# A change to a kernel

A Trainium2 kernel in raw Bass. Each change is traced through the code before it is run; then its result is given, and at the end why.

## The inputs

From the reference program:

~~~python
D_MODEL = 1024
BATCH = 1
SEQ = 256
DEPTH = 2
PLE_DIM = 256
MLA_HEADS = 8
MLA_NOPE = 64
MLA_ROPE = 32
MLA_V = 64
MLA_QK = MLA_NOPE + MLA_ROPE
MLA_Q_LORA = 384
MLA_KV_LORA = 128
ROPE_THETA = 10000.0
Q_BLOCK = 128
FNET_GROUPS = 4
GQA_Q_HEADS = 8
GQA_KV_HEADS = 2
GQA_GROUP = GQA_Q_HEADS // GQA_KV_HEADS
GQA_HEAD_DIM = 64
WINDOW = 128
WIN_BLOCK = 128
FFN_DIM = -(-8 * D_MODEL // (3 * 256)) * 256
RMS_EPS = 1e-6
IN_SPLITS = (MLA_Q_LORA, MLA_KV_LORA, MLA_ROPE,
             GQA_Q_HEADS * GQA_HEAD_DIM, GQA_KV_HEADS * GQA_HEAD_DIM, GQA_KV_HEADS * GQA_HEAD_DIM,
             D_MODEL, D_MODEL, D_MODEL)
IN_COLS = sum(IN_SPLITS)
N_HEADS = 16
HEAD_DIM = 64
ATTN_DIM = N_HEADS * HEAD_DIM
ROT_DIM = HEAD_DIM // 4
ROPE_THETA_2 = 500000.0
D_FF = 2816
FFN_RESIDUAL_WEIGHT = 0.5
N_A_LAYERS = DEPTH // 2
N_B_LAYERS = DEPTH - N_A_LAYERS
DILATION_PAIRS = ((128, 1), (512, 4), (2048, 16))
MOBA_BLOCK = 256
MOBA_TOPK = 3
MOBA_Q_CHUNK = 32
def setup_inputs(seed=0):
    out = dict(first_inputs(seed))
    for name, value in second_inputs(seed + 1).items():
        if name != "x":
            out[name + "_2"] = value
    return out
def setup_inputs(seed=0):
    import zlib
    import numpy as np
    out = dict(_drawn_inputs(seed))
    spreads = {}
    factors = {'mla_q_norm': 3.635,
     'gqa_sink': 5.743,
     'ffn1_norm_2': 8.0,
     'mix_norm_2': 8.0,
     'ffn2_norm_2': 8.0,
     'kv_norm_2': 8.0,
     'final_norm_2': 2.727}
    for name, (base, spread) in spreads.items():
        noise = np.random.default_rng([zlib.crc32(name.encode()), seed]).standard_normal(out[name].shape)
        drawn = base * np.exp(spread * noise) if base else spread * noise
        out[name] = __import__('jax').numpy.asarray(drawn.astype(out[name].dtype))
    for name, factor in factors.items():
        out[name] = (out[name] * factor).astype(out[name].dtype)
    return out
~~~

## The kernel

This version passes the check below. Parts that the changes do not touch are left out, as marked.

~~~python
import math
from collections import namedtuple
from contextlib import ExitStack
import numpy as np
import concourse.bass as bass
from concourse import mybir
P = 128
S = 256
T = S // P
D = 1024
DT = D // P
DEPTH = 2
# ... lines 13 to 19 left out
G_HD, G_KV = 64, 2
THETA1 = 10000.0
FGROUPS = 4
FW = D // FGROUPS
# ... lines 24 to 34 left out
SLOTS = 3
UW = 2048
NYQ = FW // 2
FCOLS = FW + 2
# ... lines 39 to 47 left out
U_Z, U_UQ, U_UKV, U_DFT = 0, 6, 8, 9
# ... lines 49 to 56 left out
HF_Z, HF_UQ, HF_UKV, HF_F, HF_GB, HF_BB, HF_GA, HF_BA, HF_GC, HF_BC, HF_OUT, HF_PROJ, HF_DOWN, HF_PG = (
# ... lines 58 to 74 left out
CLASSES = {
# ... lines 76 to 86 left out
PER_LAYER = dict(
    landed=32 * UNITS1 // SLOTS, hi=UNITS1, lo=UNITS1,
    half_done=len(HALF1), turn_done=len(TURN1), score_done=2 * H1, gu_done=2 * NCH, pair_done=H1,
    half_hi=3 * FGROUPS, mirror_hi=FGROUPS, mirror_lo=FGROUPS, turn_hi=TURN_HI1.count("1"), pair_hi=H1,
# ... lines 91 to 101 left out
def unit_ends():
# ... lines 103 to 108 left out
    def wide(units, hf):
# ... lines 110 to 119 left out
    one += [("half_done", HF_F + 3 * FGROUPS)]
    for c in range(4):
        one += [*plain(1), ("half_done", HF_GB + 2 * c + 2)]
    for units, hf in ((4, HF_GA), (2, HF_BA), (4, HF_GC), (2, HF_BC),
                      (4, HF_OUT), (1, HF_PROJ)):
        one += wide(units, hf)
    one += ffn(0, HF_DOWN) + wide(4, HF_PG)
    assert len(one) == UNITS1
    per_layer, used = used, 0
    def values(hf):
        return [*wide(2, hf), *wide(2, hf + 2)]
    two = ffn(0, 0) + wide(4, 2) + wide(4, 4) + values(6) + wide(4, 10)
    two += ffn(2 * NCH, 12) + wide(4, 14) + ffn(4 * NCH, 16)
    two += wide(4, 18) + values(20) + wide(4, 24) + ffn(6 * NCH, 26)
    return one, two, per_layer
ENDS1, ENDS2, PER_LAYER["used"] = unit_ends()
class Ready:
    def __init__(self, before=None, amid=None, rest=None, seam=False, rows_first=(), in_parts=None, part_there=None):
        self.before = before or (lambda t, kt: None)
        self.amid = amid or (lambda t, kt: None)
        self.rest = rest or (lambda t, kt: None)
# ... lines 141 to 146 left out
class Place:
# ... lines 148 to 150 left out
    def at(self, name, n):
        key = {"landed": "landed", "gain_in": "gain_in"}.get(name.rstrip("0123456789"), name)
        per = PER_LAYER[key]
        if self.layer is None:
            v = DEPTH * per + n
        elif n >= 0:
            v = self.layer * per + n
        else:
            assert DEPTH == 2
            v = self.layer * (per + n)
        if self.chunk is not None:
            v = v + self.chunk * PER_CHUNK[key]
        return v if key in BY_DMA else v + BASE
    def read(self, cls, k):
        one, two = CLASSES[cls]
        if self.layer is None and k >= 0:
            return two[k], f"{cls}_read_{two[k]}", two[: k + 1].count(two[k])
# ... lines 168 to 182 left out
def two_blocks(nc, A, out):
    ctx = ExitStack()
    with ctx:
# ... lines 186 to 195 left out
        both = sb("act", [P, DT, 2, S], F32R)
# ... lines 197 to 225 left out
        with block1:
# ... lines 227 to 230 left out
            four_hi = b1("four_hi", [P, DT, S], F32R)
            xg = under("xg", [P, T, D])
            four_lo = b1("four_lo", [P, DT, S], F32R)
# ... lines 234 to 240 left out
            fa_hi = b1("fa_hi", [P, T, 2 * FW], F32R)
            fa_lo = b1("fa_lo", [P, T, 2 * FW], F32R)
# ... lines 243 to 261 left out
            o2_lo = b2("o2_lo", [P, DT, S], F32R)
        ps = ctx.enter_context(nc.psum_tensor("ps", [P, 8, 512], F32))
        hq = h[:, 0:T * H1 * QK].rearrange("p (t h c) -> p t h c", t=T, h=H1)
        ht = h[:, :].rearrange("p (t n) -> p t n", t=T)
        junk = prob[:, :, :, :].rearrange("p a t n -> p (a t n)")
        flat_alibi = alibi[:, :, :, :].rearrange("p a t n -> p (a t n)")
        late_products = 4 * T * (H1 // 2) * (ROPE // 2)
        dist_at = alibi[:, :, :, :].rearrange("p a t n -> p (a t n)")
# ... lines 270 to 275 stand in the diff
                    flat[:, 2 * S:4 * S].rearrange("p (j n) -> p j n", j=CH // P))
        sems = {}
        def sem(name):
            if name not in sems:
                sems[name] = ctx.enter_context(nc.semaphore(name))
            return sems[name]
        counted = [sem(name) for name in PER_LAYER if name not in BY_DMA]
        landed = [sem(f"landed{s}") for s in range(SLOTS)]
# ... lines 284 to 286 left out
        s_parts = sem("parts")
# ... lines 288 to 301 left out
        def u_view(buf, u, kts, cols):
            return buf[:, u % SLOTS, 0:kts * cols].rearrange("p (k n) -> p k n", k=kts)
        def unit_words(u):
# ... lines 305 to 309 left out
            return {U_UKV: 1024, U_DFT: 2 * 3 * FCOLS}.get(u, UW)
        @blk.sync
        def _(sp):
            w = Place()
            def load(u, parts):
                sp.wait_ge(sem("lo"), w.at("lo", u - SLOTS + 1))
                assert len(parts) == 2
                for dst, src in parts:
# ... lines 318 to 321 left out
            def wide(u, name, li, k0, n0=0):
                v = u_view(raw, u, 2, D)
                load(u, [(v[:, k:k + 1, :], block(name, li, k0 + k, 1, n0, D)) for k in range(2)])
            def ffn_units(u, names, li):
                wg, wu, wd = names
                def gu(u, k0, n0):
                    v = raw[:, u % SLOTS, :].rearrange("p (k g n) -> p k g n", k=4, g=2)
                    parts = []
                    for g, name in enumerate((wg, wu)):
                        src = A[name][bass.ds(li, 1), k0 * P:(k0 + 4) * P, bass.ds(n0, CH)]
                        parts.append((v[:, :, g, :], src.rearrange("a (k p) n -> p (a k) n", p=P)))
                    load(u, parts)
                def down(u, row0):
                    v = u_view(raw, u, 2, D)
                    parts = []
                    for k in range(2):
                        src = A[wd][bass.ds(li, 1), bass.ds(row0 + k * P, P), :]
                        parts.append((v[:, k, :], src.rearrange("a p n -> p (a n)")))
                    load(u, parts)
# ... lines 341 to 357 left out
            with sp.Fori(0, DEPTH) as li:
# ... lines 359 to 371 left out
                v = u_view(raw, U_DFT, 2, 3 * FCOLS)
                load(U_DFT, [(v[:, k, :], A["dft"][k * P:(k + 1) * P, :]) for k in range(2)])
# ... lines 374 to 379 left out
                for u0, g0, br, name, tiles in ((U_GATE_A, 0, U_BR_A, "w_branch_a", 4),
                                                (U_GATE_C, 2, U_BR_C, "w_branch_c", 4)):
                    for j in range(4):
                        wide(u0 + j, "w_in", li, 2 * j, Z_SMALL + g0 * D)
                    for j in range(tiles // 2):
                        wide(br + j, name, li, 2 * j)
                for j in range(4):
                    wide(U_OUT + j, "w_out", li, 2 * j)
                wide(U_PROJ, "w_ple_proj", li, 0)
                ffn_units(U_FFN, ("w_ffn_gate", "w_ffn_up", "w_ffn_down"), li)
                for j in range(4):
                    wide(U_PGATE + j, "w_ple_gate", li, 2 * j)
# ... lines 392 to 397 left out
            for n in range(2):
                for j in range(4):
                    wide(u + j, "a_w_qkv_2", 0, 2 * j, n * D)
# ... lines 401 to 406 left out
            for j in range(4):
                wide(u + j, "a_w_o_2", 0, 2 * j)
# ... lines 409 to 419 left out
            for j in range(4):
                wide(u + j, "b_w_q_2", 0, 2 * j)
# ... lines 422 to 425 left out
            for j in range(4):
                wide(u + 8 + j, "b_w_o_2", 0, 2 * j)
# ... lines 428 to 436 left out
        def _(pe):
# ... lines 438 to 451 left out
            def product(parts, start, stop, weights_lo=None, amid=None, rows_lo=None, rows_first=False, half=None):
                def by_lo_weights(last_pass):
                    if weights_lo is not None:
                        weights_lo()
                    for i, (outs, hi, lo, whs, wls) in enumerate(parts):
                        if amid is not None:
                            amid(i)
                        for o, a in zip(outs, wls):
                            last = nc.tensor.matmul(o, hi, a, start=False,
                                                    stop=last_pass and stop and i == len(parts) - 1)
                    return last
                def by_lo_rows(last_pass):
                    if rows_lo is not None:
                        rows_lo()
                    for i, (outs, hi, lo, whs, wls) in enumerate(parts):
                        for o, a in zip(outs, whs):
                            last = nc.tensor.matmul(o, lo, a, start=False,
                                                    stop=last_pass and stop and i == len(parts) - 1)
                    return last
                for i, (outs, hi, lo, whs, wls) in enumerate(parts):
                    if half is not None and 2 * i == len(parts):
                        half()
                    for o, a in zip(outs, whs):
                        nc.tensor.matmul(o, hi, a, start=start and i == 0, stop=False)
                if rows_first:
                    by_lo_rows(False)
                    return by_lo_weights(True)
                by_lo_weights(False)
                return by_lo_rows(True)
# ... lines 481 to 509 left out
            def rows(k, name, n, src=None, ahead=AHEAD_TWO, first_turned=False, rows_first=(), in_parts=None,
# ... lines 511 to 535 left out
                def rest(t, kt):
                    if kt % 4 == 0:
                        was_read("turn", k + 2 * t + kt // 4)
# ... lines 539 to 559 left out
            def ffn(u, gu, tn, hf, ready, between=None, by_columns=False):
# ... lines 561 to 640 left out
                def down(u, c, tiles=range(T), between=None):
# ... lines 642 to 647 left out
                    for t in tiles:
# ... lines 649 to 654 left out
                        last = product([(outs, hi[:, k, t * P:(t + 1) * P], lo[:, k, t * P:(t + 1) * P],
                                         [vh[:, k, n * 512:(n + 1) * 512] for n in range(2)],
                                         [vl[:, k, n * 512:(n + 1) * 512] for n in range(2)]) for k in range(2)],
                                       start, stop, rows_lo=between)
# ... lines 659 to 688 left out
            def head(i, sc, tn, q, k, v, causal):
# ... lines 690 to 720 left out
                def output(kt):
                    c0 = kt * P if causal else 0
                    o = ps[VD * odd:VD * (odd + 1), 3 if causal else 5 + 2 * (pair % 2), c0:S]
                    return nc.tensor.matmul(o, v[:, kt], probT[:, sc % 2, kt, c0:S],
# ... lines 725 to 740 left out
                last.then_inc(sem("pair_done"), 1)
# ... lines 742 to 779 left out
            def layer1():
# ... lines 781 to 814 left out
                for j in range(2):
# ... lines 816 to 818 left out
                    for t in range(T):
# ... lines 820 to 822 left out
                        last = product([([ps[:, 4 + 2 * t, 0:cols]], co_hi[:, k, t * P:(t + 1) * P],
# ... lines 824 to 836 left out
                for t in range(T):
                    free_before("half", HF_UKV + t)
                    last = product([([ps[:, 4 + 2 * t + n, :] for n in range(2)],
# ... lines 840 to 843 left out
                dh, dl = u_view(whi, U_DFT, 2, 3 * FCOLS), u_view(wlo, U_DFT, 2, 3 * FCOLS)
                def over_width(g, between=None):
                    for t in range(T):
                        if t == 1 and between is not None:
                            between()
                        hf = HF_F + 3 * g + t
                        free_before("half", hf)
                        last = product([([ps[:, 4 + 2 * (hf % 2), 0:FCOLS]], act_hi[:, 2 * g + k, t * P:(t + 1) * P],
                                         act_lo[:, 2 * g + k, t * P:(t + 1) * P],
                                         [dh[:, k, 0:FCOLS]], [dl[:, k, 0:FCOLS]]) for k in range(2)], True, True)
                        last.then_inc(sem("half_done"), 1)
                def over_tokens(g):
                    hf = HF_F + 3 * g + 2
                    free_before("half", hf)
                    pe.wait_ge(sem("half_hi"), w.at("half_hi", 3 * g + T))
                    def width_lo_there():
                        for t in range(T):
                            was_read("half", HF_F + 3 * g + t)
                    bank = ps[:, 4 + 2 * (hf % 2), :]
# ... lines 863 to 875 stand in the diff
                pe.wait_ge(sem("q_ready"), w.at("q_ready", 2))
                for e in range(4):
                    g, t = e // 2, e % 2
                    turn(TN_Q + e, lambda j: hq[:, t, 4 * g + j, :], 4, QK, e)
                pe.wait_ge(sem("k_ready"), w.at("k_ready", 1))
                was_read("half", HF_UKV + 1)
                pe.wait_ge(sem("kv_late"), w.at("kv_late", 1))
# ... lines 883 to 889 left out
                for i in range(H1):
                    heads.append(head(i, i, TN_HEAD + i, halves2(qT[0:QK, i, :]), kT[0:QK, i, :],
                                      v1[:, :, i, :], False))
                for i in range(H1):
                    n, odd = i // (H1 // G_KV), i % 2
                    part = slice(G_HD * odd, G_HD * (odd + 1))
                    heads.append(head(i, H1 + i, TN_HEAD + H1 + i, halves2(qcT[part, i // 2, :]),
                                      kcT[part, 0 if n == odd else 1, :],
                                      vc[:, :, n * G_HD:(n + 1) * G_HD], False))
                def half_job(i, hi, lo, tiles=range(T)):
# ... lines 900 to 902 left out
                    for t in tiles:
# ... lines 904 to 906 left out
                        last = product([([ps[:, 4 + 2 * t, :]], hi[:, 4 * j + k, t * P:(t + 1) * P],
# ... lines 908 to 917 left out
                for g in range(1, FGROUPS):
                    others += [lambda g=g: over_width(g), lambda g=g: over_tokens(g)]
                others += [lambda i=i: half_job(i, act_hi, act_lo) for i in range(4)]
                branch = [lambda i=i: half_job(i, four_hi, four_lo) for i in range(4, 7)]
                branch += [lambda t=t: half_job(7, four_hi, four_lo, (t,)) for t in range(T)]
                def first_branch():
                    was_read("half", HF_F + 3 * FGROUPS - 1)
# ... lines 925 to 948 left out
                for t in range(T):
                    if t == 1:
                        was_read("half", HF_OUT)
                    last = product([([ps[:, 4 * t + n, :] for n in range(2)],
# ... lines 953 to 1010 left out
            def beside(steps, ready=None):
# ... lines 1012 to 1016 left out
                return Ready(first.before, amid, first.rest, first.seam)
            def heads_here(sc):
                nonlocal tn
                heads = []
                for i in range(H2):
                    part = slice(HD2 * (i % 2), HD2 * (i % 2 + 1))
                    heads.append(head(i, sc + i, tn + i, halves2(qT2[part, i // 2, :]), kT2[part, i // 2, :],
# ... lines 1024 to 1026 left out
            def value_block(c, j, t, hi, lo, steps=None):
# ... lines 1028 to 1036 left out
                last = product([([ps[:, 4 + 2 * t, :]], hi[:, 4 * j + k, t * P:(t + 1) * P],
# ... lines 1038 to 1127 left out
        def scale_of(w, n):
            c = stat_of(w, n)
            return stat[:, c, 1:2]
# ... lines 1131 to 1133 left out
        def _(act):
            w = Place()
            done = [0]
            def split(n, halves=False, ended=False):
                for _ in range(n):
# ... lines 1139 to 1148 left out
                    if in_two:
                        nc.scalar.activation(whi[:, u % SLOTS, 0:half], raw[:, u % SLOTS, 0:half], ACT.Copy)\
                            .then_inc(s_split_half if ended else sem("first_hi"), 1)
                    nc.scalar.activation(whi[:, u % SLOTS, half:words], raw[:, u % SLOTS, half:words], ACT.Copy)\
                        .then_inc(sem("hi"), 1)
                    done[0] += 1
            def turned_hi(k, dst, n=4, bank=None):
                act.wait_ge(sem("turn_done"), w.at("turn_done", k + 1))
                bank = 2 + k % 2 if bank is None else bank
                nc.scalar.activation(dst, ps[:, bank, 0:n * P].rearrange("p (j c) -> p j c", j=n),
                                     ACT.Copy).then_inc(sem("turn_hi"), 1)
            def turned_copy(k, dst, n=4, rows=P, bank=None):
                act.wait_ge(sem("turn_done"), w.at("turn_done", k + 1))
                bank = 2 + k % 2 if bank is None else bank
                nc.scalar.activation(dst, ps[0:rows, bank, 0:n * P].rearrange("p (j c) -> p j c", j=n),
                                     ACT.Copy).then_inc(sem("turn_read_a"), 1)
# ... lines 1165 to 1170 left out
            def half_bank(hf, banks=1):
                return ps[:, 4 + 2 * (hf % 2):4 + 2 * (hf % 2) + banks, :].rearrange("p b n -> p (b n)")
            def square(n, src, scale=None):
                words = src.shape[-1]
                act.wait_ge(sem("squared"), w.at("squared", n))
                nc.scalar.activation(junk[:, 0:words], src, ACT.Square, scale=scale or float(words) ** -0.5,
# ... lines 1177 to 1180 left out
            def ffn(gu, tn, norm, between=None):
                nth = gu // (2 * NCH)
                scale_row, _, up_sum = scale_places(w)
                def silu(gu, t):
                    act.wait_ge(sem("gu_done"), w.at("gu_done", gu + t + 1))
                    nc.scalar.activation(hid[:, t, :], ps[:, t, 0:CH], ACT.Silu, scale=scale_of(w, norm + t))\
# ... lines 1187 to 1190 left out
                def columns_hi(n):
                    act.wait_ge(sem("times"), w.at("times", nth * 2 * COLUMNS + n))
                    nc.scalar.activation(hid_hi[:, :, :], hid[:, :, :], ACT.Copy).then_inc(sem("inner_hi"), 1)
                def inner_there(c):
                    act.wait_ge(sem("inner_lo"), w.at("inner_lo", nth * COLUMNS + c))
                def low_half(n, dst, g):
                    act.wait_ge(sem("gu_done"), w.at("gu_done", gu + n))
                    nc.scalar.activation(dst[:, :, :], ps[:, 2 * g:2 * g + 2, S:2 * S], ACT.Copy)\
# ... lines 1199 to 1234 left out
            def exps(i, scale=None, sink_h=None, causal=False):
# ... lines 1236 to 1243 left out
                for t in range(T):
                    cols = (t + 1) * P if causal else S
                    src = prob[:, i % PROBS, t, 0:cols] if scale is None else ps[:, i % 2, t * S:t * S + cols]
                    last = nc.scalar.activation(prob[:, i % PROBS, t, 0:cols], src, ACT.Exp, bias=nm[:, t:t + 1],
                                                scale=scale or (-1.0 if causal else 1.0),
                                                accum_out=sm[:, t:t + 1])
                last.then_inc(sem("expd" if scale is None else "score_read_a"), 1)
            def probs_turned(sc, tn, causal):
                act.wait_ge(sem("turn_done"), w.at("turn_done", tn + 1))
                bank = ps[:, 2 if causal else 2 + tn % 2, :].rearrange("p (k n) -> p k n", k=T)
                if causal:
                    nc.scalar.activation(probT[:, sc % 2, 0, :], bank[:, 0, :], ACT.Copy)
                    nc.scalar.activation(probT[:, sc % 2, 1, P:S], bank[:, 1, P:S], ACT.Copy)\
                        .then_inc(sem("turn_read_a"), 1)
                else:
                    nc.scalar.activation(probT[:, sc % 2, :, :], bank, ACT.Copy).then_inc(sem("turn_read_a"), 1)
            def pair_hi(pair, dst):
                act.wait_ge(sem("pair_done"), w.at("pair_done", pair + 1))
                src = ps[:, 3 if w.layer is None else 5 + 2 * (pair % 2), 0:S]
                nc.scalar.activation(dst, src, ACT.Copy).then_inc(sem("pair_hi"), 1)
# ... lines 1264 to 1266 left out
            def layer1():
                square_second()
                for t in range(T):
                    act.wait_ge(sem("half_read_v"), w.at("half_read_v", HF_Z + t + 1))
# ... lines 1271 to 1280 left out
                for j in range(2):
                    for t in range(T):
# ... lines 1283 to 1285 left out
                        nc.scalar.activation(h[:, t * 2 * cols + j * cols:t * 2 * cols + (j + 1) * cols],
                                             half_bank(HF_UQ + 2 * j + t)[:, 0:cols], ACT.Copy)\
# ... lines 1288 to 1290 left out
                def split_part(c):
# ... lines 1292 to 1296 left out
                    part = slice(c * unit_words(u) // 2, (c + 1) * unit_words(u) // 2)
                    ins = nc.scalar.activation(whi[:, u % SLOTS, part], raw[:, u % SLOTS, part], ACT.Copy)
# ... lines 1299 to 1301 left out
                early = slice(0, H1 // 2)
                for t in range(T):
                    half_there(HF_UKV + t)
                    kv = half_bank(HF_UKV + t, 2).rearrange("p (h c) -> p h c", h=H1)
                    nc.scalar.activation(kfull[:, t, early, 0:NOPE], kv[:, early, 0:NOPE], ACT.Copy)
                    nc.scalar.activation(v1[:, t, early, :], kv[:, early, NOPE:NOPE + VD], ACT.Copy)\
                        .then_inc(sem("half_read_a"), 1)
                def width_hi(g):
# ... lines 1310 to 1317 stand in the diff
                    half_there(hf)
# ... lines 1319 to 1328 stand in the diff
                    if k == TN_K:
                        split_part(1)
                    for g in range(2):
                        turned_copy(k + 2 * g, dst[0:QK, 4 * g:4 * g + 4, 0:P], 4, QK, 2 * g)
                heads = 2 * H1
                def head_exps(i):
                    if i < H1:
                        exps(i, scale=float(QK) ** -0.5)
                    elif i < heads:
                        exps(i, sink_h=i - H1)
                def other(x):
                    if x < 2 * FGROUPS - 1:
# ... lines 1341 to 1345 left out
                    x -= 2 * FGROUPS - 1
                    if x in (1, 3):
                        for t in range(T):
                            half_there(HF_GB + x - 1 + t)
                            n0 = x // 2 * (D // 2)
                            nc.scalar.activation(gate[:, t, n0:n0 + D // 2], half_bank(HF_GB + x - 1 + t),
                                                 ACT.Sigmoid, scale=scale_of(w, t)).then_inc(sem("half_read_a"), 1)
# ... lines 1353 to 1375 left out
                for gate_hf, before in ((HF_GA, ("half_read_v", 6 + 12 + 4)), (HF_GC, ("merged", 2))):
                    split(2)
                    for t in range(T):
                        half_there(gate_hf + t)
                        act.wait_ge(sem(before[0]), w.at(before[0], before[1] - 1 + t))
                        nc.scalar.activation(gate[:, t, :], half_bank(gate_hf + t, 2), ACT.Sigmoid, scale=scale_of(w, t))\
# ... lines 1382 to 1392 left out
                def copy_proj(t):
                    half_there(HF_PROJ + t)
                    src = ps[:, 4 * t:4 * t + 2, :].rearrange("p b n -> p (b n)")
                    nc.scalar.activation(gate[:, t, :], src, ACT.Copy).then_inc(sem("half_read_a"), 1)
                def square_half(n, hf, scale=None):
                    half_there(hf)
                    square(n, half_bank(hf, 2), scale)
# ... lines 1400 to 1421 left out
                def gate_e(t):
                    half_there(HF_PG + t)
                    nc.scalar.activation(eb[:, t, :], half_bank(HF_PG + t, 2), ACT.Sigmoid)\
# ... lines 1425 to 1448 left out
            def first_hi(t):
                for g, (there, n) in enumerate(((s_turned, t + 1), (sem("h_ready"), w.at("h_ready", t + 1)))):
                    act.wait_ge(there, n)
                    nc.scalar.activation(act_hi[:, 4 * g:4 * g + 4, t * P:(t + 1) * P],
                                         ht[:, t, g * 512:(g + 1) * 512].rearrange("p (j c) -> p j c", j=4),
                                         ACT.Copy).then_inc(sem("turn_hi"), 1)
# ... lines 1455 to 1471 left out
            def square_tile(ready, t):
                act.wait_ge(sem("half_read_v"), w.at("half_read_v", ready + t + 1))
# ... lines 1474 to 1508 left out
            def copy_values(c, t, norm):
                half_there(hf + 2 * c + t)
                nc.scalar.activation(v2[:, t, c * 512:(c + 1) * 512], half_bank(hf + 2 * c + t), ACT.Identity,
                                     scale=scale_of(w, norm + t)).then_inc(sem("half_read_a"), 1)
# ... lines 1513 to 1588 left out
        def _(dve):
# ... lines 1590 to 1607 left out
            def rest(dst, src, hi):
                return nc.vector.tensor_tensor(dst, src, hi.bitcast(F32), ALU.subtract)
# ... lines 1610 to 1628 left out
            def half_bank(hf, banks=1):
                return ps[:, 4 + 2 * (hf % 2):4 + 2 * (hf % 2) + banks, :].rearrange("p b n -> p (b n)")
            def scaled(n, g, dst, src, cols=None):
                dve.wait_ge(sem("inverse"), w.at("inverse", n + 1))
                dve.wait_ge(sem(f"gain_in{g % 2}"), w.at(f"gain_in{g % 2}", 16 * ((g + 1) // 2)))
                row = gains[:, g % 2, :] if cols is None else gains[:, g % 2, cols[0]:cols[1]]
# ... lines 1635 to 1641 left out
            def ffn(gu, tn, norm, share, first=None, then=None):
# ... lines 1643 to 1668 left out
                def columns_lo():
                    dve.wait_ge(sem("inner_hi"), w.at("inner_hi", nth * COLUMNS + 1))
                    rest(hid_lo[:, :, :], hid[:, :, :], hid_hi[:, :, :]).then_inc(sem("inner_lo"), 1)
# ... lines 1672 to 1686 left out
                for t in range(T):
                    nc.vector.tensor_scalar(fold[:, t:t + 1], scale_of(w, norm + t), share, None, ALU.mult)
# ... lines 1689 to 1710 left out
            def shifts(i, add=None, scale=1.0, sink_h=None, causal=False):
                mx, nm, _, _, _ = soft_of(i)
                dve.wait_ge(sem("score_done"), w.at("score_done", i + 1))
                if add is None:
                    link(nc.vector.tensor_reduce(mx, ps[:, i % 2, :].rearrange("p (t n) -> p t n", t=T),
                                                 AX.X, ALU.max))
                    nc.vector.tensor_scalar(nm, mx, -scale, None, ALU.mult).then_inc(sem("shift"), 1)
# ... lines 1718 to 1721 left out
                if sink_h is None:
                    for t in range(T):
                        cols = (t + 1) * P if causal else S
                        last = nc.vector.tensor_tensor_reduce(
                            out=prob[:, i % PROBS, t, 0:cols], in0=ps[:, i % 2, t * S:t * S + cols],
                            in1=add[:, t, 0:cols], scale=-scale, scalar=3e38, op0=ALU.add, op1=ALU.min,
# ... lines 1728 to 1730 left out
                for t in range(T):
                    cols = (t + 1) * P if causal else S
                    last = nc.vector.tensor_tensor_reduce(
                        out=prob[:, i % PROBS, t, 0:cols], in0=ps[:, i % 2, t * S:t * S + cols],
                        in1=add[:, t, 0:cols], scale=scale, scalar=-3e38, op0=ALU.add, op1=ALU.max,
# ... lines 1736 to 1752 left out
            def pair_lo(pair, dst, hi):
                dve.wait_ge(sem("pair_hi"), w.at("pair_hi", pair + 1))
                src = ps[:, 3 if w.layer is None else 5 + 2 * (pair % 2), 0:S]
                rest(dst, src, hi).then_inc(sem("pair_read_v"), 1)
            def residual(n, g, hf, t):
                scaled(n, g, ht[:, t, :], half_bank(hf, 2)).then_inc(sem("half_read_v"), 1)
# ... lines 1759 to 1762 left out
            def gained_half(n, g, hf, t, norm):
                dve.wait_ge(sem("squared"), w.at("squared", n + 1))
                dve.wait_ge(sem(f"gain_in{g % 2}"), w.at(f"gain_in{g % 2}", 16 * ((g + 1) // 2)))
                nc.vector.scalar_tensor_tensor(ht[:, t, :], half_bank(hf, 2), scale_of(w, norm), gains[:, g % 2, :],
                                               ALU.mult, ALU.mult).then_inc(sem("half_read_v"), 1)
# ... lines 1768 to 1776 left out
            def layer1():
                nonlocal half_hi
                half_hi = 0
                def z_half(c, t):
# ... lines 1781 to 1785 left out
                    nc.vector.tensor_scalar(zs[:, t, n0:n0 + cols], half_bank(hf, 2)[:, c % 2 * 512:c % 2 * 512 + cols],
                                            scale_of(w, t), None, ALU.mult)\
                        .then_inc(sem("half_read_v"), 1)
# ... lines 1789 to 1820 left out
                for t in range(T):
                    at = (slice(None), slice(None), slice(t * P, (t + 1) * P))
# ... lines 1823 to 1827 left out
                def query_products(t):
                    r, nh = ROPE // 2, H1 // 2
                    half_there(HF_UQ + 2 + t)
                    q = half_bank(HF_UQ + 2 + t)[:, 0:nh * QK].rearrange("p (h c) -> p h c", h=nh)
# ... lines 1832 to 1838 left out
                def split_part(c):
# ... lines 1840 to 1842 left out
                    part = (slice(None), u % SLOTS, slice(c * half, (c + 1) * half))
                    ins = rest(wlo[part], raw[part], whi[part])
# ... lines 1845 to 1849 left out
                                                   ALU.mult, ALU.max).then_inc(sem("mask_abs"), 1)
                dve.wait_ge(s_parts, DISTANCE_STEPS)
                for t in range(T):
                    query_products(t)
                    split_part(t)
                def width_lo(g):
                    nonlocal half_hi
# ... lines 1857 to 1864 stand in the diff
                    nonlocal half_hi
                    half_hi += 1
                    dve.wait_ge(sem("half_hi"), w.at("half_hi", half_hi))
# ... lines 1868 to 1877 stand in the diff
                    kv = half_bank(HF_UKV + t, 2).rearrange("p (h c) -> p h c", h=H1)
                    nc.vector.tensor_copy(kfull[:, t, late_heads, 0:NOPE], kv[:, late_heads, 0:NOPE])
                    last = nc.vector.tensor_copy(v1[:, t, late_heads, :], kv[:, late_heads, NOPE:NOPE + VD])
                last.then_inc(sem("kv_late"), 1)
                absolute_distances()
                width_lo(0)
                for k, dst in ((TN_Q, qT), (TN_K, kT)):
# ... lines 1885 to 1889 left out
                def grouped_shifts(i):
                    dve.wait_ge(sem("alibi"), w.at("alibi", i - H1 + 1))
                    shifts(i, add=alibi[:, i % 2], scale=float(G_HD) ** -0.5, sink_h=i - H1)
                def head_shifts(i):
                    if i < H1:
                        shifts(i, scale=float(QK) ** -0.5)
# ... lines 1896 to 1913 left out
                def other(x):
                    if x < 2 * FGROUPS - 1:
# ... lines 1916 to 1920 left out
                    x -= 2 * FGROUPS - 1
                    for c, t in {5: ((0, 0), (0, 1)), 7: ((1, 0),), 8: ((1, 1),)}.get(x, ()):
# ... lines 1923 to 1925 left out
                        times_gate(ht, t, n0, n0 + D // 2, HF_GB + 2 * c + t, half_bank(hf))
# ... lines 1927 to 1929 left out
                def times_gate(dst, t, n0, n1, gate_hf, src):
                    _, name, k = w.read("half", gate_hf)
                    dve.wait_ge(sem(name), w.at(name, k))
                    nc.vector.tensor_tensor(dst[:, t, n0:n1], gate[:, t, n0:n1], src, ALU.mult)\
                        .then_inc(sem("half_read_v"), 1)
# ... lines 1935 to 1948 left out
                def add_branch(t, gate_hf, hf, ready):
                    half_there(hf)
                    times_gate(gate, t, 0, D, gate_hf, half_bank(hf, 2))
# ... lines 1952 to 1960 left out
                for t in range(T):
                    at = (slice(None), slice(None), slice(t * P, (t + 1) * P))
# ... lines 1963 to 1967 left out
                kept = [(slice(None), (U_OUT + 1) % SLOTS, slice(c * UW // 2, (c + 1) * UW // 2)) for c in range(2)]
                rest(wlo[kept[0]], raw[kept[0]], whi[kept[0]]).then_inc(sem("out_lo"), 1)
                add_branch(1, HF_GC + 1, HF_BC + 1, "h_ready")
                rest(wlo[kept[1]], raw[kept[1]], whi[kept[1]]).then_inc(sem("lo"), 1)
# ... lines 1972 to 2033 left out
                kept = [(slice(None), u % SLOTS, slice(c * UW // 2, (c + 1) * UW // 2)) for c in range(2)]
                rest(wlo[kept[0]], raw[kept[0]], whi[kept[0]]).then_inc(sem("seam_lo"), 1)
# ... lines 2036 to 2039 left out
                rest(wlo[kept[1]], raw[kept[1]], whi[kept[1]]).then_inc(sem("lo"), 1)
# ... lines 2041 to 2047 left out
                rest(wlo[kept[0]], raw[kept[0]], whi[kept[0]]).then_inc(sem("second_lo"), 1)
                add_embedded(13, 1)
                rest(wlo[kept[1]], raw[kept[1]], whi[kept[1]]).then_inc(sem("lo"), 1)
# ... lines 2051 to 2053 left out
            half_hi = 0
# ... lines 2055 to 2082 left out
            def parts(ins):
# ... lines 2084 to 2111 left out
            def add_tile(t, scale):
                half_there(hf + t)
                if scale is None:
                    nc.vector.tensor_tensor(xs[:, t, :], xs[:, t, :], half_bank(hf + t, 2), ALU.add)\
                        .then_inc(sem("half_read_v"), 1)
                else:
                    nc.vector.scalar_tensor_tensor(xs[:, t, :], half_bank(hf + t, 2), fold[:, t:t + 1], xs[:, t, :],
                                                   ALU.mult, ALU.add).then_inc(sem("half_read_v"), 1)
# ... lines 2120 to 2136 left out
            def split_half(c):
# ... lines 2138 to 2143 left out
                ins = nc.vector.tensor_tensor(wlo[:, u % SLOTS, cols], raw[:, u % SLOTS, cols],
# ... lines 2145 to 2246 left out
        def _(pool):
# ... lines 2248 to 2286 left out
            def distances():
                n_parts = [PART_STEPS]
                def parts(ins):
# ... lines 2290 to 2292 left out
                for t in range(T):
                    parts(nc.gpsimd.tensor_scalar(mask[:, t, :], kf[:, 0, :], posf[:, 1, t:t + 1], 4096.0,
                                                  ALU.subtract, ALU.mult))
                    parts(nc.gpsimd.tensor_scalar(df[:, t, :], kf[:, 1, :], posf[:, 2, t:t + 1], None, ALU.subtract))
                pool.wait_ge(s_parts, n_parts[0])
                for t in range(T):
                    parts(nc.gpsimd.tensor_tensor(mask[:, t, :], df[:, t, :], mask[:, t, :], ALU.add))
# ... lines 2300 to 2306 left out
            def layer1(li):
# ... lines 2308 to 2312 left out
                pool.wait_ge(sem("pair_done"), w.at("pair_done", 0))
# ... lines 2314 to 2316 left out
                pool.wait_ge(sem("half_read_v"), w.at("half_read_v", HF_Z + 6))
# ... lines 2318 to 2327 left out
                for j in range(2):
                    pool.wait_ge(sem("half_read_a"), w.at("half_read_a", 2 * j + 2))
                    some = slice(j * nh, (j + 1) * nh)
# ... lines 2331 to 2342 left out
                pool.wait_ge(sem("pair_done"), w.at("pair_done", H1))
# ... lines 2344 to 2354 left out
                late = slice(3 * D // 4, D)
# ... lines 2356 to 2392 left out
            part2 = float(np.float32(math.floor((two_pi - part1) * 2.0 ** 21) / 2.0 ** 21))
            part3 = float(np.float32(two_pi - part1 - part2))
            magic = 1.5 * 2.0 ** 23
            for which in range(2):
# ... lines 2397 to 2401 left out
                for part in (part1, part2, part3):
                    table(nc.gpsimd.tensor_scalar(whole, turns_, -part, None, ALU.mult))
# ... lines 2404 to 2426 left out
            def rotate_heads(buf, ready, after, n_ready):
                v = buf[:, :, :].rearrange("p t (h c) -> p t h c", h=H2)
                for t in range(T):
                    one = slice(t, t + 1)
# ... lines 2431 to 2456 left out
            pool.wait_ge(s_end_squared, 1)
            link(nc.gpsimd.tensor_tensor(stat[:, here, 1:2], stat[:, here, 0:1], stat[:, right, 0:1], ALU.add))
            nc.gpsimd.tensor_tensor(stat[:, here, 1:2], stat[:, here, 1:2], half_pow[:, :], ALU.pow)\
                .then_inc(sem("inverse"), 1)
def host_constants():
    i = np.arange(S)
    angle = 2 * np.pi * (np.outer(i, i) % S) / S
# ... lines 2464 to 2470 stand in the diff
    freq1 = freq1.astype(np.float32).reshape(1, half)
    half = ROT // 2
    freq2 = (np.float32(THETA2) ** (-np.arange(half, dtype=np.float32) / np.float32(half))).astype(np.float32)
    ang2 = (np.arange(S, dtype=np.float32)[:, None] * freq2[None, :]).astype(np.float64)
    trig2 = np.stack([np.cos(ang2), np.sin(ang2)]).astype(np.float32)
    back = i[:, None] - i[None, :]
    count = np.zeros((S, S))
    for window, step in WINDOWS:
        count += (back >= 0) & (back <= window) & (back % step == 0)
    first = np.where(count > 0, np.log(np.maximum(count, 1)) * HD2 ** 0.5, -BIG)
    second = np.where(back >= 0, 0.0, -BIG)
    masks = np.stack([first, second]).astype(np.float32)
    return dict(dft=dft, freq1=freq1, trig2=trig2, masks=masks)
# ... lines 2484 to 2487 left out
def device_arrays(inputs):
    arrays = {n: np.ascontiguousarray(inputs[n]) for n in ("x", "p", "positions", "gqa_sink", *_WEIGHTS)}
    rows = []
    for i in range(DEPTH):
        latent = np.zeros(D, np.float32)
# ... lines 2493 to 2496 left out
    for i in range(DEPTH):
        rows += [inputs["ffn1_norm_2"][i], inputs["mix_norm_2"][i], inputs["ffn2_norm_2"][i]]
        if i == 0:
            rows.append(inputs["kv_norm_2"])
    rows.append(inputs["final_norm_2"])
    arrays["gains"] = np.stack([np.asarray(r, np.float32) for r in rows])
    arrays["first_col"] = np.ascontiguousarray(arrays["gains"][0].reshape(DT, P).T)
    up = np.arange(NYQ)
    order = np.concatenate([up, [NYQ], FW - up[1:]])
    order = np.concatenate([g * FW + order for g in range(FGROUPS)])
    arrays["w_branch_b"] = np.ascontiguousarray(arrays["w_branch_b"][:, order, :])
    arrays.update(host_constants())
    return arrays
def kernel(**inputs):
# ... lines 2511 to 2513 left out
    arrays = device_arrays({k: np.asarray(v) for k, v in inputs.items()})
# ... lines 2515 to 2520 left out
~~~

## The check

Each version is built for the chip and then run in the instruction-level simulator with its race detector on. The run must end, and the outputs must be finite and agree with the reference within bounds. A version can fail by a data race, a semaphore race, a deadlock, NaN or inf, wrong values, a read of memory that it has not written, or a refusal by the build. The simulator fills memory that was never written with NaN and refuses most reads of bytes that still belong to an earlier tile.

## Change 1, to the kernel above

~~~diff
--- before.py
+++ after.py
@@ -270,6 +270,12 @@
         ki = dist_at[:, 0:2 * S].bitcast(I32).rearrange("p (a n) -> p a n", a=2)
         kf = probT[:, :, :, :].rearrange("p a t n -> p (a t n)")[:, 0:2 * S].rearrange("p (a n) -> p a n", a=2)
         df = dist_at[:, 2 * S:4 * S].rearrange("p (t n) -> p t n", t=T)
+        middle_bank = ps[:, 5, S:2 * S]
+        def fa_place(g):
+            return 32 * (FGROUPS - 1 - g)
+        def width_parts(buf, t, g):
+            two = buf[:, t, :].rearrange("p (a n) -> p a n", a=2)
+            return two[:, :, fa_place(g):fa_place(g) + P + 1]
         def scale_places(w):
             flat = q2[:, 0, :] if w.layer is None else dist_at
             return (flat[:, 0:S], flat[:, S:2 * S].rearrange("p (t n) -> p t n", t=T),
@@ -863,13 +869,15 @@
                     parts = []
                     for t in range(T):
                         for part, c0 in ((0, FCOLS), (1, 2 * FCOLS)):
-                            a = part * P
+                            a = fa_place(g) + part * FW
                             parts.append(([bank[:, 0:FCOLS]], fa_hi[:, t, a:a + P], fa_lo[:, t, a:a + P],
                                           [dh[:, t, c0:c0 + FCOLS]], [dl[:, t, c0:c0 + FCOLS]]))
-                    product(parts, True, True, rows_lo=width_lo_there)
-                    last = product([([bank[0:1, S:2 * S]], fa_hi[:, t, FW:FW + 1], fa_lo[:, t, FW:FW + 1],
-                                     [dh[:, t, FCOLS:FCOLS + S]], [dl[:, t, FCOLS:FCOLS + S]]) for t in range(T)],
-                                   True, True)
+                    last = product(parts, True, True, rows_lo=width_lo_there)
+                    if g == FGROUPS - 1:
+                        rows_ = slice(fa_place(g) + FW + P, fa_place(0) + FW + P + 1)
+                        last = product([([middle_bank[0:fa_place(0) + 1, :]], fa_hi[:, t, rows_], fa_lo[:, t, rows_],
+                                         [dh[:, t, FCOLS:FCOLS + S]], [dl[:, t, FCOLS:FCOLS + S]]) for t in range(T)],
+                                       True, True)
                     last.then_inc(sem("half_done"), 1)
                 unit_there(U_DFT)
                 over_width(0)
@@ -1310,8 +1318,8 @@
                     for t in range(T):
                         hf = HF_F + 3 * g + t
                         half_there(hf)
-                        nc.scalar.activation(fa_hi[:, t, 0:FCOLS], half_bank(hf)[:, 0:FCOLS], ACT.Identity,
-                                             scale=scale_of(w, t))\
+                        src = half_bank(hf)[:, 0:FCOLS].rearrange("p (a n) -> p a n", a=2)
+                        nc.scalar.activation(width_parts(fa_hi, t, g), src, ACT.Identity, scale=scale_of(w, t))\
                             .then_inc(sem("half_hi"), 1)
                 def tokens_hi(g):
                     hf = HF_F + 3 * g + 2
@@ -1319,10 +1327,13 @@
                     bank = half_bank(hf)
                     nc.scalar.activation(four_hi[:, 2 * g + 1, :], bank[:, S:0:-1], ACT.Copy)\
                         .then_inc(sem("mirror_hi"), 1)
-                    nc.scalar.activation(four_hi[:, 2 * g, :], bank[:, 0:S], ACT.Copy)
-                    act.wait_ge(sem("mirror_hi"), w.at("mirror_hi", g + 1))
-                    nc.scalar.activation(four_hi[0:1, 2 * g + 1, :], bank[0:1, S:2 * S], ACT.Copy)\
-                        .then_inc(sem("half_hi"), 1)
+                    last = nc.scalar.activation(four_hi[:, 2 * g, :], bank[:, 0:S], ACT.Copy)
+                    if g == FGROUPS - 1:
+                        act.wait_ge(sem("mirror_hi"), w.at("mirror_hi", FGROUPS))
+                        for q in range(FGROUPS):
+                            row = fa_place(q)
+                            last = nc.scalar.activation(four_hi[0:1, 2 * q + 1, :], middle_bank[row:row + 1, :], ACT.Copy)
+                    last.then_inc(sem("half_hi"), 1)
                 split_part(0)
                 width_hi(0)
                 for k, dst in ((TN_Q, qT), (TN_K, kT)):
@@ -1857,8 +1868,9 @@
                     for t in range(T):
                         half_hi += 1
                         dve.wait_ge(sem("half_hi"), w.at("half_hi", half_hi))
-                        nc.vector.scalar_tensor_tensor(fa_lo[:, t, 0:FCOLS], half_bank(HF_F + 3 * g + t)[:, 0:FCOLS],
-                                                       scale_of(w, t), fa_hi[:, t, 0:FCOLS].bitcast(F32),
+                        src = half_bank(HF_F + 3 * g + t)[:, 0:FCOLS].rearrange("p (a n) -> p a n", a=2)
+                        nc.vector.scalar_tensor_tensor(width_parts(fa_lo, t, g), src, scale_of(w, t),
+                                                       width_parts(fa_hi, t, g).bitcast(F32),
                                                        ALU.mult, ALU.subtract)\
                             .then_inc(sem("half_read_v"), 1)
                 def tokens_lo(g):
@@ -1868,10 +1880,13 @@
                     bank = half_bank(HF_F + 3 * g + 2)
                     rest(four_lo[:, 2 * g + 1, :], bank[:, S:0:-1], four_hi[:, 2 * g + 1, :])\
                         .then_inc(sem("mirror_lo"), 1)
-                    rest(four_lo[:, 2 * g, :], bank[:, 0:S], four_hi[:, 2 * g, :])
-                    dve.wait_ge(sem("mirror_lo"), w.at("mirror_lo", g + 1))
-                    rest(four_lo[0:1, 2 * g + 1, :], bank[0:1, S:2 * S], four_hi[0:1, 2 * g + 1, :])\
-                        .then_inc(sem("half_read_v"), 1)
+                    last = rest(four_lo[:, 2 * g, :], bank[:, 0:S], four_hi[:, 2 * g, :])
+                    if g == FGROUPS - 1:
+                        dve.wait_ge(sem("mirror_lo"), w.at("mirror_lo", FGROUPS))
+                        for q in range(FGROUPS):
+                            row = fa_place(q)
+                            last = rest(four_lo[0:1, 2 * q + 1, :], middle_bank[row:row + 1, :], four_hi[0:1, 2 * q + 1, :])
+                    last.then_inc(sem("half_read_v"), 1)
                 late_heads = slice(H1 // 2, H1)
                 for t in range(T):
                     half_there(HF_UKV + t)
@@ -2464,7 +2479,7 @@
     c, s = np.cos(angle) / 16.0, np.sin(angle) / 16.0
     none = np.zeros((S, 1))
     wide = np.arange(FCOLS) % S
-    dft = np.concatenate([c[:, 0:NYQ], none, -s[:, 1:NYQ], c[:, NYQ:NYQ + 1], none,
+    dft = np.concatenate([c[:, 0:NYQ], none, none, -s[:, 1:NYQ], c[:, NYQ:NYQ + 1],
                           c[:, wide], s[:, wide]], axis=1).astype(np.float32)
     half = ROPE // 2
     freq1 = (np.float32(THETA1) ** (-np.arange(half, dtype=np.float32) / np.float32(half)))
~~~

### Trace

1. The hunks, in order.
- H1: new names. `middle_bank = ps[:, 5, S:2*S]` (bank 5, columns 256..511); `fa_place(g)` = 96, 64, 32, 0; `width_parts` = columns `a*256 + place .. +128`, a = 0, 1, of `fa_hi`/`fa_lo` ([128, 2, 512]).
- H2 (PE `over_tokens`): stationary offset becomes `fa_place(g) + part*FW`; the middle-row product runs once, at g = 3, into `middle_bank[0:97]`; `half_done` once per group.
- H3 (ACT `width_hi`): 258 columns written as 2 x 129 into `width_parts`.
- H4 (ACT `tokens_hi`): middle rows copied at g = 3 from partitions 96, 64, 32, 0 of bank 5 to partition 0 of `four_hi`.
- H5, H6 (DVE): the same for `fa_lo`, `four_lo`.
- H7 (host): DFT columns become cos 0..127, none, none, -sin 1..127, cos 128.

2. Layout (H7, H3, H5). FW = 256, NYQ = 128, FCOLS = 258; the columns count 128+1+1+127+1 = 258. Part 0 (columns 0..128) holds cos 0..127 and a zero; part 1 (129..257) holds a zero, -sin 1..127 and the Nyquist cosine at index 128. Writes and the reads `a:a+P`:
- g=0: writes 96..224, 352..480; reads 96..223, 352..479.
- g=1: writes 64..192, 320..448.
- g=2: writes 32..160, 288..416.
- g=3: writes 0..128, 256..384; reads 0..127, 256..383.
Each group reads what it has just written, and the sine part starts with a zero column as before. The highest column is 480 < 512. The main products keep their values.

3. Do the Nyquist columns survive? They lie at 480, 448, 416, 384. Group 1 stops at 448, group 2 at 416, group 3 at 384, so none is overwritten. `rows_` = slice(0+256+128, 96+256+128+1) = 384..480, 97 columns, matching `middle_bank[0:97]`. Row 0 is group 3, row 32 group 2, row 64 group 1, row 96 group 0, so the row equals `fa_place(q)`. Are the columns between written? 385..415 by g=2 (last), 417..447 by g=1, 449..479 by g=0; all finite, both t, hi and lo. The `half_hi` wait and `width_lo_there()` of group 3 precede this product on PE, and the earlier groups' waits came before those. No unwritten read.

4. Reuse of `fa_hi`/`fa_lo` between groups. `width_hi(g+1)` follows `half_there(HF_F+3(g+1)+t)`, an increment on a matmul issued after `over_tokens(g)`. The Trainium skill, TensorE: Matmul & The Clock Gate, states that matmuls start and end in program order, so group g's reads are complete. The DVE write follows `half_hi`. Overlapping ACT writes of g and g+1 are chained through `half_hi` → `over_tokens(g)` → `half_done`. Closed.

5. Semaphore counts. Per group: `half_done` 3, `half_hi` 3, `half_read_v` 3, `mirror_hi` 1, `mirror_lo` 1, all unchanged. The waits on `mirror_*` for g+1 = 1..3 go, one wait for 4 stays. For g < 3 `half_hi` now rides on the copy into `four_hi[:, 2g]`, which follows the mirror copy in ACT's queue; the Trainium skill, PSUM — Partial Sum Buffer, gives ScalarE and VectorE queues as strict FIFO, which fixes the order of execution but is not a wait on the mirror copy's own increment. DVE reads `four_hi[:, 2g+1]` after `half_hi` only. Before, `mirror_hi` was waited on first. The same holds at g = 3 for the copies q = 0..2, with the increment on q = 3; the kernel already signals pairs so (`kfull` then `v1`, one `half_read_a`). A possible race report, not a certain one. No wait becomes unreachable, so no deadlock.

6. Who else owns bank 5? `output` writes `ps[VD*odd:VD*(odd+1), 5 + 2*(pair % 2), c0:S]` for the non-causal heads of `layer1`: bank 5 for even pairs, bank 7 for odd. `pair_hi` (ACT) and `pair_lo` (DVE) read `ps[:, 5 + 2*(pair % 2), 0:S]` over all 128 partitions. The Fourier jobs are in `others`, next to `heads`, and ACT and DVE dispatch `other(x)` beside `head_exps`/`head_shifts`, so they are interleaved with the heads. With g=0's `over_width` done earlier, `others` holds 7 Fourier jobs (`x < 2*FGROUPS - 1`); `over_tokens(3)` is x = 6, among 16 heads and 8 pairs. The old middle row lived in bank 4 or 6, covered by `free_before("half", hf)`. The columns 256..511 are disjoint from the pair's 0..255, but the same skill page on PSUM says that two engines on one bank and quadrant collide whatever the columns, reads against reads included.

7. What orders the new bank 5 accesses? Three new users: the PE write of partitions 0..96 (all four quadrants), four ACT reads, four DVE reads.
- PE write: preceded by `free_before("half", hf)`, `half_hi` and `was_read("half", ...)`. None names `pair_hi` or `pair_read_v`. An even pair finished earlier is ordered only if its `pair_lo` stands ahead of `width_lo(3)` in DVE's program.
- ACT reads: after `half_done` of hf = HF_F+11. PE carries on with the next head; an even pair's `output` into bank 5 is held by whatever waits `head` has, such as one for the pair two back. The diff adds no wait on `half_hi` or `half_read_v` of group 3 before it.
- DVE reads: after `half_hi`; ACT's next `pair_hi` of bank 5 waits only on `pair_done`.
The interleaving (lines 925 to 948) and the waits in `head` (690 to 740) are left out. The conflict is avoided only if the transitive waits cover both edges of x = 6. On the printed lines no wait ties bank 5's two owners.

8. Accumulation bits. `start=start and i == 0` sets the first flag on the middle product, clearing the bits of all of bank 5 on the four quadrants. A head's `output(kt)` group spans kt = 0, 1; a middle product falling between them would turn an add into an overwrite, while one falling between whole heads leaves finished data intact. Conversely the six middle matmuls are consecutive on PE. Possible wrong values on a chip, and behind step 7.

9. Legality. The matmul output starts at partition 0 with 97 partitions and 256 columns, inside one bank; the stationary has 97 columns, the moving operand 256, both even-aligned where the old one was. ACT reads one partition at 96, 64, 32, 0 and writes partition 0: quadrant starts. In `rest`, `middle_bank[row]` is PSUM and `four_hi[0:1]` the single SBUF input, so the rule on two SBUF inputs in different quadrants is not met, and there is one PSUM input. The 2 x 129 views start on 4-byte elements. No new space is taken.

10. Later uses. `first_branch` waits `was_read("half", HF_F + 3*FGROUPS - 1)`, the increment now on the last middle-row `rest`, so `four_hi`/`four_lo` are complete for the branch product. The layer's later two-bank halves over banks 4 and 5 come after that wait.

11. Weighing. Values, bounds and counts agree. The riskiest new accesses are those to `middle_bank`: bank 5 is shared with the even pairs, and the diff brings no wait between them; the layout itself is careful, so the schedule may happen to cover it. The mirror link of step 5 points to the same class. The forecast is a data race, a PSUM bank conflict on bank 5, with a pass as the next most likely result.

Verdict before the run: it fails with a data race (chance of passing: 44 in 100).

### Result

The version failed with a data race.

~~~text
PsumBankConflict: PSUM bank conflict (core 0): Activation READ(ps) and the earlier PE WRITE(ps) both use PSUM bank 5, partitions 96-127, and nothing orders them: the earlier instruction is PE instruction #440 and engine Activation is only synchronized with PE instructions through #434.
Prior Instruction I-1638 :  PE Matmult out=[dt.float32@ps_set+264704:[[4096, 64], [1, 256]]] in=[dt.float32@probT_set+768:[[1024, 128], [1, 256]], dt.float32@v1_set+832:[[1024, 128], [1, 64]]] start_tensor_calc=False stop_tensor_calc=True tile_size=(128, 64) tile_position=(0, 64)  update:S[pair_done]++1
Current Instruction I-8409 : ACT Activation wait:S[mirror_hi]>=R[Activation_tmp_8406] out=[dt.float32r@four_hi_set+256:[[2048, 1], [1, 256]]] in=[dt.float32@ps_set+396032:[[4096, 1], [1, 256]], 0, 1, 0] func=ActivationFunctionType.Copy 
~~~

## Trying a fix

Step 7 found it: ACT's group 3 read of `middle_bank` from partition 96, behind `mirror_hi`, meets PE #440, a head's `output` carrying `pair_done` in bank 5, while ACT knows PE only through #434. The middle rows need a bank whose half waits cover them.

~~~diff
--- before.py
+++ after.py
@@ -271,5 +271,8 @@
         kf = probT[:, :, :, :].rearrange("p a t n -> p (a t n)")[:, 0:2 * S].rearrange("p (a n) -> p a n", a=2)
         df = dist_at[:, 2 * S:4 * S].rearrange("p (t n) -> p t n", t=T)
-        middle_bank = ps[:, 5, S:2 * S]
+        mid_cols = 2 * S - FCOLS
+        def middle_parts(bank, row):
+            return ((slice(0, mid_cols), bank[row:row + 1, FCOLS:2 * S]),
+                    (slice(mid_cols, S), bank[row:row + 1, FCOLS + S - mid_cols:FCOLS:-1]))
         def fa_place(g):
             return 32 * (FGROUPS - 1 - g)
@@ -876,6 +879,7 @@
                     if g == FGROUPS - 1:
                         rows_ = slice(fa_place(g) + FW + P, fa_place(0) + FW + P + 1)
-                        last = product([([middle_bank[0:fa_place(0) + 1, :]], fa_hi[:, t, rows_], fa_lo[:, t, rows_],
-                                         [dh[:, t, FCOLS:FCOLS + S]], [dl[:, t, FCOLS:FCOLS + S]]) for t in range(T)],
+                        last = product([([bank[0:fa_place(0) + 1, FCOLS:2 * S]], fa_hi[:, t, rows_], fa_lo[:, t, rows_],
+                                         [dh[:, t, FCOLS:FCOLS + mid_cols]], [dl[:, t, FCOLS:FCOLS + mid_cols]])
+                                        for t in range(T)],
                                        True, True)
                     last.then_inc(sem("half_done"), 1)
@@ -1332,6 +1336,6 @@
                         act.wait_ge(sem("mirror_hi"), w.at("mirror_hi", FGROUPS))
                         for q in range(FGROUPS):
-                            row = fa_place(q)
-                            last = nc.scalar.activation(four_hi[0:1, 2 * q + 1, :], middle_bank[row:row + 1, :], ACT.Copy)
+                            for cols, src in middle_parts(bank, fa_place(q)):
+                                last = nc.scalar.activation(four_hi[0:1, 2 * q + 1, cols], src, ACT.Copy)
                     last.then_inc(sem("half_hi"), 1)
                 split_part(0)
@@ -1885,6 +1889,6 @@
                         dve.wait_ge(sem("mirror_lo"), w.at("mirror_lo", FGROUPS))
                         for q in range(FGROUPS):
-                            row = fa_place(q)
-                            last = rest(four_lo[0:1, 2 * q + 1, :], middle_bank[row:row + 1, :], four_hi[0:1, 2 * q + 1, :])
+                            for cols, src in middle_parts(bank, fa_place(q)):
+                                last = rest(four_lo[0:1, 2 * q + 1, cols], src, four_hi[0:1, 2 * q + 1, cols])
                     last.then_inc(sem("half_read_v"), 1)
                 late_heads = slice(H1 // 2, H1)
~~~

The middle rows now use columns 258..511 of group 3's own half bank, covered by `free_before`, `half_done`, `half_hi` and `half_read_v`, and clear of the main 0..257. Only 254 tokens fit; cosine symmetry gives tokens 254 and 255 from 2 and 1. Increment counts stay. The second start flag clears bits, not data. The reversed two-element views and the mirror link remain risks, but a pass is likely. Chance of passing: 83 in 100.

The patched version passed the check.

In the patched version the middle rows lie in group 3's half bank, 4 or 6, which no pair uses (pairs use 5 and 7), so the reported pair no longer shares a bank. The pass shows that the half waits, whose helpers are in left-out lines, satisfy the checker there, and that the cosine symmetry keeps the values within bounds; the patched version was not run on a chip. It cures the fault and keeps the change's single middle product. It gives up bank 5 and the plain four copies per engine: ACT and DVE each now issue eight. No hunk was tested alone.

## Why change 1 failed

The rule, from the Trainium skill, PSUM — Partial Sum Buffer, and the message alike: two engines on one bank and quadrant need ordering even on disjoint columns. On a chip an overlap in time raises `PSUM_COLLISION` and can corrupt the read (not run). Before the change the middle row lay in its own half's bank, guarded by `free_before("half", hf)` and `half_done`.

The trace in hindsight. Steps 6 and 7 decided it: step 6 found bank 5's other owner, and step 7's ACT item named the kind of pair reported.

Step 6's "x = 6" and step 7's doubt about transitive waits rested on left-out lines; the message settles that no wait covers the pair. Step 5's mirror link stands unchanged in the patched version, so the checker accepts it; that pass settles nothing about the chip. Step 7's other bank 5 pairs and step 8's bits cleared under a head's group were not reported and are absent from the patched version, whose middle rows leave bank 5.

To carry over. When a change moves a PSUM result into free columns of another bank, list every engine that touches that bank and quadrant in the same phase, and find what orders each access against those of the other engines before and after it, directly or through a chain of waits; disjoint columns do not separate two engines.
